# Neighbourhood-attention phase: deeper buffering of the softmax row sums and their reciprocals, with a new order of vector-engine work in each slot

A Trainium2 kernel in raw Bass, reviewed for correctness before it was run.

## The reference

~~~python
import jax, jax.numpy as jnp
from jax import lax
import numpy as np
D_MODEL = 1024
BATCH = 1
SEQ = 512
DEPTH = 1
DEC_BATCH = 1
DEC_SEQ = 512
PAST_LEN = 128
GRID_W = 64
HA = 4
DK_A = 128
DV_A = 128
CONV_K = 5
CHUNK = 64
HB = 8
DH_B = 64
WIN_ROWS = 8
WIN_COLS = 16
N_EXPERTS = 16
EC_FACTOR = 2
D_EXPERT = 2048
RMS_EPS = 1e-6
N_MOD = 6
A_QKV_W = HA * DK_A * 2 + HA * DV_A
A_Z_W = HA * DV_A
A_W = HA * DV_A
B_W = HB * DH_B
IN_WIDTHS = (A_QKV_W, A_Z_W, 2 * HA, 2 * HA, B_W, B_W, B_W, D_MODEL, D_MODEL)
IN_WIDTH = sum(IN_WIDTHS)
kernel_name = "hybrid_deltanet_natten_ec_moe_encoder"
def _rmsnorm(x, g):
    xf = x.astype(jnp.float32)
    y = xf * lax.rsqrt(jnp.mean(xf * xf, axis=-1, keepdims=True) + RMS_EPS)
    return (y * g.astype(jnp.float32)).astype(x.dtype)
def _l2norm(x):
    xf = x.astype(jnp.float32)
    return xf * lax.rsqrt(jnp.sum(xf * xf, axis=-1, keepdims=True) + 1e-6)
def _centred_dwconv(x, w):
    C = x.shape[-1]
    return lax.conv_general_dilated(
        x, w[:, None, :].astype(x.dtype), window_strides=(1,),
        padding=[(CONV_K // 2, CONV_K // 2)],
        dimension_numbers=("NWC", "WIO", "NWC"), feature_group_count=C)
def _gated_delta_chunked(q, k, v, g, beta):
    Bx, L, H, DK = q.shape
    DV = v.shape[-1]
    n = L // CHUNK
    def chunks(t):
        return t.reshape(Bx, n, CHUNK, H, t.shape[-1]).transpose(1, 0, 3, 2, 4)
    qc, kc, vc = chunks(q), chunks(k), chunks(v)
    gc = jnp.cumsum(g.reshape(Bx, n, CHUNK, H).transpose(1, 0, 3, 2), axis=-1)
    bc = beta.reshape(Bx, n, CHUNK, H).transpose(1, 0, 3, 2)
    incl = jnp.tril(jnp.ones((CHUNK, CHUNK), dtype=bool))
    strict = jnp.tril(jnp.ones((CHUNK, CHUNK), dtype=bool), -1)
    diff = gc[..., :, None] - gc[..., None, :]
    decay = jnp.where(incl, jnp.exp(jnp.where(incl, diff, 0.0)), 0.0)
    kk = jnp.einsum("nbhid,nbhjd->nbhij", kc, kc)
    lower = jnp.where(strict, bc[..., :, None] * kk * decay, 0.0)
    rhs = jnp.concatenate([vc * bc[..., None], kc * (bc * jnp.exp(gc))[..., None]], axis=-1)
    sol = lax.linalg.triangular_solve(lower + jnp.eye(CHUNK, dtype=lower.dtype), rhs,
                                      left_side=True, lower=True, unit_diagonal=True)
    u, w = sol[..., :DV], sol[..., DV:]
    qk = jnp.einsum("nbhid,nbhjd->nbhij", qc, kc) * decay
    def step(S, xs):
        q_i, k_i, u_i, w_i, qk_i, g_i = xs
        v_new = u_i - jnp.einsum("bhck,bhkv->bhcv", w_i, S)
        o = (jnp.einsum("bhck,bhkv->bhcv", q_i * jnp.exp(g_i)[..., None], S)
             + jnp.einsum("bhij,bhjv->bhiv", qk_i, v_new))
        g_last = g_i[..., -1:]
        S = (S * jnp.exp(g_last)[..., None]
             + jnp.einsum("bhck,bhcv->bhkv", k_i * jnp.exp(g_last - g_i)[..., None], v_new))
        return S, o
    S0 = jnp.zeros((Bx, H, DK, DV), jnp.float32)
    _, o = lax.scan(step, S0, (qc, kc, u, w, qk, gc))
    return o.transpose(1, 0, 3, 2, 4).reshape(Bx, L, H, DV)
def _deltanet_branch(qkv, z, beta_logit, alpha, a_log, dt_bias, conv_w, gn_w):
    Bx, L, _ = qkv.shape
    qkv = jax.nn.silu(_centred_dwconv(qkv, conv_w))
    q, k, v = jnp.split(qkv, [HA * DK_A, 2 * HA * DK_A], axis=-1)
    q = _l2norm(q.reshape(Bx, L, HA, DK_A)) * (DK_A ** -0.5)
    k = _l2norm(k.reshape(Bx, L, HA, DK_A))
    v = v.reshape(Bx, L, HA, DV_A).astype(jnp.float32)
    beta = jax.nn.sigmoid(beta_logit.astype(jnp.float32)).reshape(Bx, L, 2, HA)
    g = -jnp.exp(a_log.astype(jnp.float32)) * jax.nn.softplus(
        alpha.astype(jnp.float32).reshape(Bx, L, 2, HA) + dt_bias.astype(jnp.float32))
    flip = lambda t: jnp.flip(t, axis=1)
    o_f = _gated_delta_chunked(q, k, v, g[:, :, 0], beta[:, :, 0])
    o_b = flip(_gated_delta_chunked(flip(q), flip(k), flip(v), flip(g[:, :, 1]), flip(beta[:, :, 1])))
    o = o_f + o_b
    o = (o * lax.rsqrt(jnp.mean(o * o, axis=-1, keepdims=True) + RMS_EPS) * gn_w.astype(jnp.float32)
         * jax.nn.silu(z.astype(jnp.float32).reshape(Bx, L, HA, DV_A)))
    return o.reshape(Bx, L, A_W).astype(qkv.dtype)
def _neighbourhood_attention(q, k, v, rpb):
    Bx, L, _ = q.shape
    rows = L // GRID_W
    wr = min(WIN_ROWS, rows)
    shp = (Bx, rows, GRID_W, HB, DH_B)
    qg = q.reshape(shp) * (DH_B ** -0.5)
    kg = k.reshape(shp)
    vg = v.reshape(shp)
    cols = jnp.arange(GRID_W)
    col_idx = jnp.clip(cols - WIN_COLS // 2, 0, GRID_W - WIN_COLS)[:, None] + jnp.arange(WIN_COLS)
    col_off = col_idx - cols[:, None] + (WIN_COLS - 1)
    def row_block(i):
        r0 = jnp.clip(i - wr // 2, 0, rows - wr)
        kb = lax.dynamic_slice_in_dim(kg, r0, wr, axis=1)[:, :, col_idx]
        vb = lax.dynamic_slice_in_dim(vg, r0, wr, axis=1)[:, :, col_idx]
        qi = lax.dynamic_index_in_dim(qg, i, axis=1, keepdims=False)
        s = jnp.einsum("bjhd,brjchd->bhjrc", qi, kb).astype(jnp.float32)
        row_off = r0 + jnp.arange(wr) - i + (WIN_ROWS - 1)
        bias = rpb[:, row_off][:, :, col_off]
        s = s + jnp.transpose(bias, (0, 2, 1, 3)).astype(jnp.float32)[None]
        p = jax.nn.softmax(s.reshape(Bx, HB, GRID_W, wr * WIN_COLS), axis=-1).reshape(s.shape)
        return jnp.einsum("bhjrc,brjchd->bjhd", p.astype(vb.dtype), vb)
    o = lax.map(row_block, jnp.arange(rows))
    return jnp.transpose(o, (1, 0, 2, 3, 4)).reshape(Bx, L, B_W)
def _mixer(h, w_in, conv_w, a_log, dt_bias, gn_w, rpb, w_oa, w_ob, w_out):
    proj = h @ w_in
    split_points = np.cumsum(IN_WIDTHS)[:-1].tolist()
    qkv_a, z_a, beta_a, alpha_a, q_b, k_b, v_b, gate_a, gate_b = jnp.split(proj, split_points, axis=-1)
    o_a = _deltanet_branch(qkv_a, z_a, beta_a, alpha_a, a_log, dt_bias, conv_w, gn_w)
    o_b = _neighbourhood_attention(q_b, k_b, v_b, rpb)
    merged = jax.nn.sigmoid(gate_a) * (o_a @ w_oa) + jax.nn.sigmoid(gate_b) * (o_b @ w_ob)
    return merged @ w_out
def _expert_choice_moe(h, w_router, w_gate, w_up, w_down):
    Bx, L, D = h.shape
    T = Bx * L
    cap = EC_FACTOR * T // N_EXPERTS
    ht = h.reshape(T, D)
    probs = jax.nn.softmax((ht @ w_router).astype(jnp.float32), axis=-1)
    gates, idx = lax.top_k(probs.T, cap)
    def expert(args):
        idx_e, gate_e, wg, wu, wd = args
        xe = ht[idx_e]
        he = jax.nn.silu(xe @ wg) * (xe @ wu)
        return (he @ wd) * gate_e[:, None].astype(xe.dtype)
    ye = lax.map(expert, (idx, gates, w_gate, w_up, w_down))
    y = jnp.zeros_like(ht).at[idx.reshape(-1)].add(ye.reshape(-1, D))
    return y.reshape(Bx, L, D)
def _layer(x, c, w_ada, b_ada, norm1_g, w_in, conv_w, a_log, dt_bias, gn_w, rpb,
           w_oa, w_ob, w_out, norm2_g, w_router, w_gate, w_up, w_down):
    mod = (jax.nn.silu(c) @ w_ada + b_ada)[:, None, :]
    shift1, scale1, gate1, shift2, scale2, gate2 = jnp.split(mod, N_MOD, axis=-1)
    h = _rmsnorm(x, norm1_g) * (1 + scale1) + shift1
    x = x + gate1 * _mixer(h, w_in, conv_w, a_log, dt_bias, gn_w, rpb, w_oa, w_ob, w_out)
    h = _rmsnorm(x, norm2_g) * (1 + scale2) + shift2
    x = x + gate2 * _expert_choice_moe(h, w_router, w_gate, w_up, w_down)
    return x
def setup_inputs(seed: int = 0) -> dict:
    key = jax.random.key(seed)
    ks = jax.random.split(key, 24)
    nrm = lambda k, shp, s: jax.random.normal(k, shp, jnp.float32) * s
    dt = jnp.exp(jax.random.uniform(ks[10], (DEPTH, 2, HA), jnp.float32,
                                    minval=float(np.log(1e-3)), maxval=float(np.log(1e-1))))
    return {
        "x_prompt": nrm(ks[0], (BATCH, SEQ, D_MODEL), 1.0),
        "x_sample": nrm(ks[1], (DEC_BATCH, DEC_SEQ, D_MODEL), 1.0),
        "c_prompt": nrm(ks[2], (BATCH, D_MODEL), 1.0),
        "c_sample": nrm(ks[3], (DEC_BATCH, D_MODEL), 1.0),
        "w_ada": nrm(ks[4], (DEPTH, D_MODEL, N_MOD * D_MODEL), D_MODEL ** -0.5),
        "b_ada": nrm(ks[5], (DEPTH, N_MOD * D_MODEL), 0.02),
        "norm1_g": 1.0 + nrm(ks[6], (DEPTH, D_MODEL), 0.02),
        "w_in": nrm(ks[7], (DEPTH, D_MODEL, IN_WIDTH), D_MODEL ** -0.5),
        "conv_w": nrm(ks[8], (DEPTH, CONV_K, A_QKV_W), CONV_K ** -0.5),
        "a_log": jnp.log(jax.random.uniform(ks[9], (DEPTH, 2, HA), jnp.float32, minval=1.0, maxval=16.0)),
        "dt_bias": dt + jnp.log(-jnp.expm1(-dt)),
        "gn_w": 1.0 + nrm(ks[11], (DEPTH, DV_A), 0.02),
        "rpb": nrm(ks[12], (DEPTH, HB, 2 * WIN_ROWS - 1, 2 * WIN_COLS - 1), 0.02),
        "w_oa": nrm(ks[13], (DEPTH, A_W, D_MODEL), A_W ** -0.5),
        "w_ob": nrm(ks[14], (DEPTH, B_W, D_MODEL), B_W ** -0.5),
        "w_out": nrm(ks[15], (DEPTH, D_MODEL, D_MODEL), D_MODEL ** -0.5),
        "norm2_g": 1.0 + nrm(ks[16], (DEPTH, D_MODEL), 0.02),
        "w_router": nrm(ks[17], (DEPTH, D_MODEL, N_EXPERTS), D_MODEL ** -0.5),
        "w_gate": nrm(ks[18], (DEPTH, N_EXPERTS, D_MODEL, D_EXPERT), D_MODEL ** -0.5),
        "w_up": nrm(ks[19], (DEPTH, N_EXPERTS, D_MODEL, D_EXPERT), D_MODEL ** -0.5),
        "w_down": nrm(ks[20], (DEPTH, N_EXPERTS, D_EXPERT, D_MODEL), D_EXPERT ** -0.5),
        "final_g": 1.0 + nrm(ks[21], (D_MODEL,), 0.02),
    }
def reference(x_prompt, x_sample, c_prompt, c_sample, w_ada, b_ada, norm1_g, w_in, conv_w, a_log,
              dt_bias, gn_w, rpb, w_oa, w_ob, w_out, norm2_g, w_router, w_gate, w_up, w_down, final_g):
    def trunk(x, c):
        for l in range(DEPTH):
            x = _layer(x, c, w_ada[l], b_ada[l], norm1_g[l], w_in[l], conv_w[l], a_log[l], dt_bias[l],
                       gn_w[l], rpb[l], w_oa[l], w_ob[l], w_out[l], norm2_g[l], w_router[l],
                       w_gate[l], w_up[l], w_down[l])
        return _rmsnorm(x, final_g)
    y_prompt = trunk(x_prompt, c_prompt)
    y_sample = trunk(x_sample, c_sample)
    return (y_prompt, y_sample)
_drawn_inputs = setup_inputs
def setup_inputs(seed=0):
    import zlib
    import numpy as np
    out = dict(_drawn_inputs(seed))
    spreads = {}
    factors = {'norm1_g': 3.298, 'gn_w': 4.468, 'rpb': 7.283, 'norm2_g': 2.814, 'final_g': 2.756}
    for name, (base, spread) in spreads.items():
        noise = np.random.default_rng([zlib.crc32(name.encode()), seed]).standard_normal(out[name].shape)
        drawn = base * np.exp(spread * noise) if base else spread * noise
        out[name] = __import__('jax').numpy.asarray(drawn.astype(out[name].dtype))
    for name, factor in factors.items():
        out[name] = (out[name] * factor).astype(out[name].dtype)
    return out
~~~

## The kernel before

This version passed the check below.

Parts that the change does not touch are left out, as marked.

~~~python
from contextlib import ExitStack
import concourse.bass as bass
from concourse import mybir
F32 = mybir.dt.float32
F32R = mybir.dt.float32r
U32 = mybir.dt.uint32
ALU = mybir.AluOpType
ACT = mybir.ActivationFunctionType
AX_X = mybir.AxisListType.X
P = 128
D_MODEL = 1024
SEQ = 512
GROUPS = 2
TOK = GROUPS * SEQ
KD = D_MODEL // P
TPG = SEQ // P
NT = TOK // P
GRID_W = 64
ROWS = SEQ // GRID_W
HA = 4
DK = 128
CONV_K = 5
CHUNK = 64
NCHUNK = SEQ // CHUNK
HB = 8
DH = 64
PAIRS = HB * DH // P
WIN_ROWS = 8
WIN_COLS = 16
NE = 16
CAP = 2 * SEQ // NE
D_EXPERT = 2048
EPS = 1e-6
BIG = 1e30
A_W = HA * DK
OFF_Z = 3 * A_W
OFF_SMALL = 4 * A_W
OFF_QB = OFF_SMALL + 4 * HA
OFF_GA = OFF_QB + 3 * HB * DH
OFF_GB = OFF_GA + D_MODEL
ADA_BLOCK = 512
ADA_FIRST = 2 * D_MODEL // ADA_BLOCK
ADA_TILES = ADA_BLOCK // P
EARLY_TILES = (3 * HB * DH + 2 * D_MODEL) // P
GATE_TILE = 3 * HB * DH // P
BETA, CUM, ECUM, BECUM, EREST, LOGD, ETOT = range(7)
NQ = 8
VB, VN1, VC = 0, 16, 24
VROWS = 40
CROWS = 12 * CONV_K + 1
LEVELS = 6
WCOLS = 48
RPB_C = 2 * WIN_COLS - 1
RPB_R = 2 * WIN_ROWS - 1
RPB_FRONT = 15 * RPB_R + 7 + 8
RPB_RUN = WCOLS * RPB_R
RPB_LEN = RPB_FRONT + RPB_RUN
KEY_TILES = [(0, 2), (0, 3), (1, 4), (2, 4)]
BIAS_W = 896
# ... lines 60 to 78 left out
def shared_buffers(nc, ctx, outer):
    def sb(name, shape, dt=F32):
        return ctx.enter_context(nc.sbuf_tensor(name, shape, dt))
    m = {name: outer.enter_context(nc.sbuf_tensor(name, shape, F32))
# ... lines 83 to 92 left out
def first_buffers(nc, ctx, m):
    def sb(name, shape):
        return ctx.enter_context(nc.sbuf_tensor(name, shape, F32))
    def sem(name):
        return ctx.enter_context(nc.semaphore(name))
# ... lines 98 to 112 left out
def phase_prepare(nc, a, m, ps, first):
    with ExitStack() as ctx:
        def sb(name, shape, dt=F32):
            return ctx.enter_context(nc.sbuf_tensor(name, shape, dt))
        def sem(name):
            return ctx.enter_context(nc.semaphore(name))
# ... lines 119 to 172 left out
        with nc.Block() as block:
# ... lines 174 to 290 left out
            def _(act):
# ... lines 292 to 297 left out
                for t in range(NT):
                    if t % TPG == 0:
                        act.wait_ge(x_in[t // TPG], 16)
                    if t:
                        act.wait_ge(ssq_done, t)
                    act.activation(junk[:, :], xt[:, t, :], ACT.Square, accum_out=ssq[:, t:t + 1]).then_inc(ssq_done, 1)
                act.wait_ge(mul_ready, 2)
                for n in range(1, GROUPS * KD, 2):
# ... lines 306 to 330 left out
            def _(dve):
# ... lines 332 to 341 left out
                for t in range(NT):
                    dve.tensor_scalar(xt[:, t, :], xt[:, t, :], rinv[:, t:t + 1], None, ALU.mult).then_inc(xn_done, 1)
                for b in range(ADA_FIRST):
                    dve.wait_ge(modrow_ps, b + 1)
# ... lines 346 to 367 left out
                dve.wait_ge(nal_done, 1)
                dve.tensor_scalar(sp1[:, :, :], nal[:, :, :], 1.0, None, ALU.add).then_inc(al_done, 1)
                dve.wait_ge(nal_done, 2)
                st.do(dve.scalar_tensor_tensor(out=al[:, :, :], in0=al[:, :, :], scalar=0.0, in1=sp1[:, :, :],
                                               op0=ALU.max, op1=ALU.add))
                dve.wait_ge(act_step, 2)
                dve.scalar_tensor_tensor(out=tab[:, LOGD, :, :], in0=al[:, :, :], scalar=-1.0,
                                         in1=bcast(ealog[:, :], 1, NT), op0=ALU.mult, op1=ALU.mult).then_inc(logd_done, 1)
                st.do(dve.tensor_scalar(eb[:, :, :], eb[:, :, :], 1.0, None, ALU.add))
                st.do(dve.reciprocal(tab[:, BETA, :, :], eb[:, :, :]))
                dve.wait_ge(cum_ps, 1)
                for d in range(2):
# ... lines 380 to 392 left out
A_TILES = 4 * HA
PROJ_TILES = A_TILES + GATE_TILE
# ... lines 395 to 410 left out
def phase_project(nc, a, m, ps, conv_dram, early_dram, mod_dram, first):
    NU = PROJ_TILES * GROUPS
    NORMS = 2 * HA * GROUPS
    ADA_PIECES = 2 * KD
    wraw, w_in = first["wraw"], first["w_in"]
    with ExitStack() as ctx:
        def sb(name, shape, dt=F32):
            return ctx.enter_context(nc.sbuf_tensor(name, shape, dt))
        sems = []
        def sem(name):
            sems.append(nc.alloc_semaphore(name))
# ... lines 422 to 464 left out
        with nc.Block() as block:
# ... lines 466 to 622 left out
            def _(dve):
# ... lines 624 to 631 left out
                def convolve(u):
# ... lines 633 to 641 left out
                    w = [m["convT"][:, (3 * tap + b) * HA + h:(3 * tap + b) * HA + h + 1] for tap in range(CONV_K)]
                    st.do(dve.tensor_scalar(acc, pre[:, c % 2, 0:SEQ], w[0], None, ALU.mult))
                    for tap in range(1, CONV_K):
                        ins = dve.scalar_tensor_tensor(out=acc, in0=pre[:, c % 2, tap:tap + SEQ], scalar=w[tap], in1=acc,
# ... lines 646 to 657 left out
                for u in range(NU):
# ... lines 659 to 662 left out
                    if u == 2 * A_TILES + 1:
                        dve.wait_ge(norm_ps, NORMS)
                        ss = ps[:, 4, 0:2 * HA * NT].rearrange("p (h b t) -> p h b t", h=HA, b=2)
                        dve.tensor_scalar(msq[:, :, 0, :], ss[:, :, 0, :], EPS, float(DK), ALU.add, ALU.mult).then_inc(msq_done, 1)
                        dve.tensor_scalar(msq[:, :, 1, :], ss[:, :, 1, :], EPS, None, ALU.add).then_inc(msq_done, 1)
                        dve.wait_ge(brow_in, 16 * 8)
                        for half in range(2):
# ... lines 670 to 674 left out
def phase_deltanet(nc, a, m, ps, conv_dram, first):
    NU = HA * GROUPS
    LV = LEVELS - 1
# ... lines 678 to 681 left out
    HALVES = [slice(0, CHUNK), slice(CHUNK, P)]
    HW = TPG * CHUNK
    with ExitStack() as ctx:
        def sb(name, shape, dt=F32):
            return ctx.enter_context(nc.sbuf_tensor(name, shape, dt))
        sems = []
        def sem(name):
            sems.append(nc.alloc_semaphore(name))
# ... lines 690 to 771 left out
        with nc.Block() as block:
# ... lines 773 to 1068 left out
            def _(act):
# ... lines 1070 to 1090 left out
                def squares(n):
                    act.wait_ge(o_ps, n + 1)
                    for t in range(TPG):
                        if n * TPG + t:
                            act.wait_ge(osq_done, n * TPG + t)
                        if n >= 1:
                            act.wait_ge(mso_done, n)
                        act.activation(junk[:, :], ps[:, 3, t * P:(t + 1) * P], ACT.Square, accum_out=ssqo[:, t:t + 1]).then_inc(osq_done, 1)
                decay(0)
                channels(0)
# ... lines 1101 to 1227 left out
                                make_qn(n + 1)
                            if n >= 1:
                                gated_out(n - 1)
                    if more:
                        differences(n + 1)
                    for i in range(NCHUNK):
                        for d in range(2):
                            t, half = place(chunks(d)[i])
                            if i > 0:
                                dve.wait_ge(ws_ps[d], n * NC1 + i)
                                dve.tensor_tensor(vnew[d][half, t, :], vnew[d][half, t, :], ps[half, 5 + 2 * d, 0:P],
                                                  ALU.subtract).then_inc(vnew_done[d], 1)
                        for d in range(2):
                            c = chunks(d)[i]
                            if i < NC1:
                                dve.wait_ge(kv_ps[d], n * NC1 + i + 1)
                                kv = ps[:, 5 + 2 * d, P:2 * P]
                                if i == 0:
                                    dve.tensor_copy(state[d][:, 1, :], kv).then_inc(state_done[d], 1)
                                else:
                                    tt = n % GROUPS * TPG + c // 2
                                    dve.scalar_tensor_tensor(out=state[d][:, i + 1, :], in0=state[d][:, i, :],
                                                             scalar=tab[:, ETOT + c % 2, tt, head(n, d):head(n, d) + 1], in1=kv,
                                                             op0=ALU.mult, op1=ALU.add).then_inc(state_done[d], 1)
                        if more:
                            if i in (1, 2):
                                make_vb(n + 1, i - 1)
                            if i == 4:
                                make_x(n + 1, 0)
                            if i == 5:
                                make_qk(n + 1, 0)
                            if i == 6:
                                make_x(n + 1, 1)
                    if more:
                        make_qk(n + 1, 1)
                mean_square(NU - 1)
                normed_out(NU - 1)
                gated_out(NU - 1)
        nc.clear_and_free_semaphores(sems)
        nc.all_engine_barrier()
def phase_attention(nc, a, m, ps, early_dram, first):
    NW = PAIRS * GROUPS * 2 * TPG
    PER_PAIR = NW // PAIRS
    GTILES = 2 * KD
    GUNITS = GTILES * GROUPS
    TERMS = 3 * KD
    PER_SLOT = GUNITS * TERMS // NW
    KINDS = [(16, 48), (0, 48), (0, 32)]
    KIND_OF = [0, 1, 1, 2]
    KIND_AT = [0, 256, 640]
    hh, hl = m["hh"], m["hl"]
    rel, outside = first["rel"], first["outside"]
    with ExitStack() as ctx:
        def sb(name, shape, dt=F32):
            return ctx.enter_context(nc.sbuf_tensor(name, shape, dt))
        def sem(name):
            return ctx.enter_context(nc.semaphore(name))
        bias = sb("bias", [P, 2, BIAS_W])
        qk1 = sb("qk1", [P, 2, GROUPS, SEQ])
        both = first["cqkv"][:, :, :, :].rearrange("p i b c -> p (i b c)")
        qT = [both[:, 0:TOK].rearrange("p (g t) -> p g t", g=GROUPS), qk1[:, 0, :, :]]
        kT = [both[:, TOK:2 * TOK].rearrange("p (g t) -> p g t", g=GROUPS), qk1[:, 1, :, :]]
        vT = both[:, 2 * TOK:3 * TOK].rearrange("p (g t) -> p g t", g=GROUPS)
        vtok = sb("vtok", [P, GROUPS, TPG, P])
        sc = sb("scores", [P, 2, 3 * P])
        low = sb("low", [P, 2])
        pr = sb("pr", [P, 2, 3 * P])
        den = sb("den", [P, 2])
        rden = sb("rden", [P, 2])
        pT = sb("pT", [P, 2, 3 * P])
        otok = sb("otok", [P, GROUPS, TPG, P])
        wg = [first["cz"][:, :, :].rearrange("p i c -> p (i c)").rearrange("p (k c) -> p k c", k=KD), sb("wg1", [P, KD, P])]
        ghi = [sb(f"ghi{i}", [P, KD, P], F32R) for i in range(2)]
        glo = [sb(f"glo{i}", [P, KD, P], F32R) for i in range(2)]
        gst = [m["gate2"][:, g * SEQ:(g + 1) * SEQ] for g in range(GROUPS)]
        wg_in = [sem(f"wg_in{i}") for i in range(2)]
        ghi_done = sem("ghi_done")
        glo_done = sem("glo_done")
        gate_ps = sem("gate_ps")
        gate_sb = sem("gate_sb")
        gate_out = [sem(f"gate_out{g}") for g in range(GROUPS)]
        qk_in = [sem(f"qk_in{i}") for i in range(2)]
        v_in = sem("v_in")
        bias_done = sem("bias_done")
        vt_ps = sem("vt_ps")
        vtok_sb = sem("vtok_sb")
        s_ps = sem("s_ps")
        sc_done = sem("sc_done")
        low_done = sem("low_done")
        exp_done = sem("exp_done")
        pT_ps = sem("pT_ps")
        pT_sb = sem("pT_sb")
        pv_ps = sem("pv_ps")
        rden_done = sem("rden_done")
        otok_done = sem("otok_done")
        obT_ps = sem("obT_ps")
        ob_done = sem("ob_done")
        def unit(w):
            h, r = divmod(w, PER_PAIR)
            g, r = divmod(r, 2 * TPG)
            t, hp = divmod(r, 2)
            return h, g, hp, t
        def width(t):
            return (KEY_TILES[t][1] - KEY_TILES[t][0]) * P
        NPAIR = NW // 2
        PER_HEADS = PER_PAIR // 2
        OUT_AT = {}
        V_AT = {0: (0, 0), 1: (0, 1)}
        for h in range(PAIRS):
            OUT_AT[PER_HEADS * h + 6] = (h, 0)
            OUT_AT[PER_HEADS * h + 10] = (h, 1)
            if h + 1 < PAIRS:
                V_AT[PER_HEADS * h + 7] = (h + 1, 0)
                V_AT[PER_HEADS * h + 11] = (h + 1, 1)
        SLOTS = NPAIR + 3
        with nc.Block() as block:
            @block.sync
            def _(sp):
                w_in = a["w_in"].rearrange("a (k p) n -> p (a k) n", p=P)
                early_v = early_dram[0:GATE_TILE * P, :].rearrange("(b h p) (g t) -> b h p g t", p=P, b=3, g=GROUPS)
                def load_pair(h):
                    if h >= 2:
                        sp.wait_ge(s_ps, PER_PAIR * (h - 1))
                    sp.dma_start(qT[h % 2], early_v[0, h]).then_inc(qk_in[h % 2], 16)
                    sp.dma_start(kT[h % 2], early_v[1, h]).then_inc(qk_in[h % 2], 16)
                def load_v(h):
                    if h >= 1:
                        sp.wait_ge(vt_ps, GROUPS * h)
                    sp.dma_start(vT, early_v[2, h]).then_inc(v_in, 16)
                def load_gate(tile):
                    if tile >= 2:
                        sp.wait_ge(glo_done, tile - 1)
                    sp.dma_start(wg[tile % 2][:, :, :], w_in[:, :, OFF_GA + tile * P:OFF_GA + (tile + 1) * P]).then_inc(wg_in[tile % 2], 16)
                load_pair(0)
                load_gate(0)
                load_v(0)
# ... lines 1364 to 1387 left out
            def _(pe):
# ... lines 1389 to 1414 left out
                def turn_out(h, g):
                    pe.wait_ge(otok_done, PER_PAIR * h + (g + 1) * 2 * TPG)
                    pe.wait_ge(vtok_sb, min(GROUPS * (h + 1) + g, GROUPS * PAIRS))
                    if h + g:
# ... lines 1419 to 1432 left out
                def turn(w):
                    h, g, hp, t = unit(w)
                    pe.wait_ge(exp_done, w + 1)
                    if w >= 2:
                        pe.wait_ge(pT_sb, w - 1)
                    for i in range(width(t) // P):
                        mm = pe.transpose(ps[:, 4 + w % 2, i * P:(i + 1) * P], pr[:, w % 2, i * P:(i + 1) * P], ident)
                    mm.then_inc(pT_ps, 1)
                def values(w):
                    h, g, hp, t = unit(w)
                    k0, k1 = KEY_TILES[t]
                    pe.wait_ge(vtok_sb, GROUPS * h + g + 1)
                    pe.wait_ge(pT_sb, w + 1)
                    if w >= 4:
                        pe.wait_ge(otok_done, w - 3)
                    for i in range(k1 - k0):
                        mm = pe.matmul(ps[:, 6 + w // 2 % 2, w % 2 * DH:(w % 2 + 1) * DH], pT[:, w % 2, i * P:(i + 1) * P],
                                       vtok[:, g, k0 + i, hp * DH:(hp + 1) * DH], start=(i == 0), stop=(i == k1 - k0 - 1))
                    mm.then_inc(pv_ps, 1)
                for s in range(SLOTS):
                    if s < NPAIR:
                        scores(2 * s)
                        scores(2 * s + 1)
                    if s in V_AT:
                        turn_v(*V_AT[s])
                    if s < NPAIR:
                        gates(TERMS // 3)
                    if 1 <= s < NPAIR + 1:
                        turn(2 * s - 2)
                        turn(2 * s - 1)
                    if s < NPAIR:
                        gates(TERMS // 3)
                    if 2 <= s < NPAIR + 2:
                        values(2 * s - 4)
                        values(2 * s - 3)
                    if s in OUT_AT:
                        turn_out(*OUT_AT[s])
                    if s < NPAIR:
                        gates(TERMS // 3)
                assert not list(products)
            @block.scalar
            def _(act):
                gates_v = early_dram[GATE_TILE * P:, :].rearrange("(j p) t -> j p t", p=P)
                def split(tile):
                    act.wait_ge(wg_in[tile % 2], 16 * (tile // 2 + 1))
                    if tile >= 2:
                        act.wait_ge(gate_ps, GROUPS * (tile - 1))
                    act.activation(ghi[tile % 2][:, :, :], wg[tile % 2][:, :, :], ACT.Copy).then_inc(ghi_done, 1)
                def keep_gate(u):
                    tile, g = divmod(u, GROUPS)
                    act.wait_ge(gate_ps, u + 1)
                    if tile >= 1:
                        act.wait_ge(gate_out[g], 16 * tile)
                    act.activation(gst[g], ps[:, 1, :], ACT.Copy).then_inc(gate_sb, 1)
                    act.wait_ge(gate_sb, u + 1)
                    act.dma_start(gates_v[tile][:, g * SEQ:(g + 1) * SEQ], gst[g]).then_inc(gate_out[g], 16)
                def keep_probs(v):
                    h, g, hp, t = unit(v)
                    act.wait_ge(pT_ps, v + 1)
                    if v >= 2:
                        act.wait_ge(pv_ps, v - 1)
                    act.activation(pT[:, v % 2, 0:width(t)], ps[:, 4 + v % 2, 0:width(t)], ACT.Copy).then_inc(pT_sb, 1)
                def expose(w):
                    h, g, hp, t = unit(w)
                    act.wait_ge(low_done, w + 1)
                    if w >= 2:
                        act.wait_ge(pT_ps, w - 1)
                        act.wait_ge(rden_done, w - 1)
                    act.activation(pr[:, w % 2, 0:width(t)], sc[:, w % 2, 0:width(t)], ACT.Exp, scale=-1.0,
                                   bias=low[:, w % 2:w % 2 + 1],
                                   accum_out=den[:, w % 2:w % 2 + 1]).then_inc(exp_done, 1)
                split(0)
                for s in range(SLOTS):
                    if 1 <= s < NPAIR + 1:
                        keep_gate(s - 1)
                    if s in V_AT:
                        h, g = V_AT[s]
                        act.wait_ge(vt_ps, GROUPS * h + g + 1)
                        if h >= 1:
                            act.wait_ge(pv_ps, PER_PAIR * (h - 1) + (g + 1) * 2 * TPG)
                        act.activation(vtok[:, g, :, :], ps[:, 0, :], ACT.Copy).then_inc(vtok_sb, 1)
                    if 1 <= s < NPAIR + 1:
                        keep_probs(2 * s - 2)
                        keep_probs(2 * s - 1)
                    if s < NPAIR:
                        expose(2 * s)
                        expose(2 * s + 1)
                        if s % 2 == 0 and s // 2 + 1 < GTILES:
                            split(s // 2 + 1)
                for g in range(GROUPS):
                    act.wait_ge(gate_out[g], 16 * GTILES)
            @block.vector
            def _(dve):
                def split(tile):
                    dve.wait_ge(ghi_done, tile + 1)
                    dve.tensor_tensor(glo[tile % 2][:, :, :], wg[tile % 2][:, :, :], ghi[tile % 2][:, :, :].bitcast(F32),
                                      ALU.subtract).then_inc(glo_done, 1)
                def biased(w):
                    h, g, hp, t = unit(w)
                    n = width(t)
                    if g == 0 and t == 0:
                        dve.wait_ge(bias_done, 6 * h + 3 * (hp + 1))
                    dve.wait_ge(s_ps, w + 1)
                    if w >= 2:
                        dve.wait_ge(exp_done, w - 1)
                    at = KIND_AT[KIND_OF[t]]
                    dve.tensor_tensor(sc[:, w % 2, 0:n], ps[:, 2 + w % 2, 0:n], bias[:, hp, at:at + n],
                                      ALU.subtract).then_inc(sc_done, 1)
                    dve.wait_ge(sc_done, w + 1)
                    dve.tensor_reduce(low[:, w % 2:w % 2 + 1], sc[:, w % 2, 0:n], AX_X, ALU.min).then_inc(low_done, 1)
                def weighed(v):
                    h, g, hp, t = unit(v)
                    dve.wait_ge(pv_ps, v // 2 * 2 + 2)
                    dve.wait_ge(rden_done, v + 1)
                    if h >= 1 and v % (2 * TPG) == 0:
                        dve.wait_ge(obT_ps, GROUPS * (h - 1) + g + 1)
                    dve.tensor_scalar(otok[:, g, t, hp * DH:(hp + 1) * DH], ps[:, 6 + v // 2 % 2, v % 2 * DH:(v % 2 + 1) * DH],
                                      rden[:, v % 2:v % 2 + 1], None, ALU.mult).then_inc(otok_done, 1)
                def inverse(v):
                    dve.wait_ge(exp_done, v + 1)
                    if v >= 2:
                        dve.wait_ge(otok_done, v - 1)
                    dve.reciprocal(rden[:, v % 2:v % 2 + 1], den[:, v % 2:v % 2 + 1]).then_inc(rden_done, 1)
                split(0)
                for s in range(SLOTS):
                    if s < NPAIR:
                        biased(2 * s)
                        biased(2 * s + 1)
                    if 2 <= s < NPAIR + 2:
                        weighed(2 * s - 4)
                        weighed(2 * s - 3)
                    if 1 <= s < NPAIR + 1:
                        inverse(2 * s - 2)
                        inverse(2 * s - 1)
                    if s < NPAIR and s % 2 == 0 and s // 2 + 1 < GTILES:
                        split(s // 2 + 1)
                    if s in OUT_AT:
                        h, g = OUT_AT[s]
                        dve.wait_ge(obT_ps, GROUPS * h + g + 1)
                        dst = m["obT"][:, h, g * SEQ:(g + 1) * SEQ]
                        dve.tensor_copy(dst.rearrange("p (r c) -> p r c", r=ROWS),
                                        ps[:, 0, :].rearrange("p (c r) -> p r c", r=ROWS)).then_inc(ob_done, 1)
QUARTERS = 4
FW = D_EXPERT // QUARTERS
FT = FW // P
HALF = KD * FW // 2
TURNS = [("u", 0), ("g", 1), ("u", 1), ("d", 0), ("g", 2), ("u", 2), ("d", 1), ("g", 3), ("u", 3), ("d", 2), ("g", 0), ("d", 3)]
TURNS_LAST = TURNS[:10] + TURNS[11:]
RAW_SLOTS = 8
def load_half(eng, a, raw, raw_in, e, kind, n, half, slot, ahead=0):
    w = a[{"g": "w_gate", "u": "w_up", "d": "w_down"}[kind]].rearrange("a e (k p) n -> p (a e) k n", p=P)[:, ahead:]
    if kind == "d":
        k, k0 = FT // 2, n * FT + half * (FT // 2)
        src = w[:, bass.ds(e, 1), k0:k0 + k, :]
    else:
        k, k0 = KD // 2, half * (KD // 2)
        src = w[:, bass.ds(e, 1), k0:k0 + k, n * FW:(n + 1) * FW]
    eng.dma_start(raw[slot].rearrange("p (k n) -> p k n", k=k), src.rearrange("p e k n -> p (e k) n")).then_inc(raw_in[slot], 16)
def late_buffers(nc, ctx):
    def sb(name, shape, dt=F32):
        return ctx.enter_context(nc.sbuf_tensor(name, shape, dt))
    late = {}
    late["mergedT"] = sb("mergedT", [P, KD, TOK])
    late["gate1"] = sb("gate1", [P, GROUPS, D_MODEL])
    late["mul2row"] = sb("mul2row", [P, GROUPS, D_MODEL])
    late["shift2"] = sb("shift2", [P, GROUPS, D_MODEL])
    late["wout"] = sb("wout", [P, KD, D_MODEL])
    late["wr"] = sb("wr", [P, KD, NE])
    late["route_in"] = ctx.enter_context(nc.semaphore("route_in"))
    return late
def phase_merge(nc, a, m, ps, late, early_dram, mod_dram, x_in):
    JOBS = 2 * GROUPS
    with ExitStack() as ctx:
        def sb(name, shape, dt=F32):
            return ctx.enter_context(nc.sbuf_tensor(name, shape, dt))
        def sem(name):
            return ctx.enter_context(nc.semaphore(name))
        wj = [sb(f"wj{i}", [P, KD, P]) for i in range(2)]
        graw = [sb(f"graw{i}", [P, 2, TOK]) for i in range(2)]
        sig = sb("sig", [P, GROUPS, 2, SEQ])
        wide = sb("wide", [P, GROUPS, 2, SEQ])
        norm2 = sb("norm2", [P, D_MODEL])
        rows_in = sem("rows_in")
        mul2_done = sem("mul2_done")
        wj_in = [sem(f"wj_in{i}") for i in range(2)]
        graw_in = [sem(f"graw_in{i}") for i in range(2)]
        wide_ps = sem("wide_ps")
        sig_done = sem("sig_done")
        wide_done = sem("wide_done")
        merged_done = sem("merged_done")
        with nc.Block() as block:
            @block.sync
            def _(sp):
                gates_v = early_dram[GATE_TILE * P:, :].rearrange("(b j p) t -> p b j t", p=P, b=2)
                w_oa = a["w_oa"].rearrange("a (k p) n -> p (a k) n", p=P)
                w_ob = a["w_ob"].rearrange("a (k p) n -> p (a k) n", p=P)
                def vector(i, count, g=0, groups=1):
                    return bass.AP(mod_dram.tensor, (g * 6 + i) * D_MODEL, [[0, count], [6 * D_MODEL, groups], [1, D_MODEL]])
                for jj in range(KD // 2):
                    for i in range(2):
                        sp.wait_ge(wide_done, jj * (2 * JOBS) + 4 * (i + 1))
# ... lines 1634 to 1700 left out
def phase_route(nc, a, m, ps, late, x2_dram, h2_dram, raw, raw_in, x_in):
    NR = GROUPS * NE
    xt = m["hT"]
    with ExitStack() as ctx:
        def sb(name, shape, dt=F32):
            return ctx.enter_context(nc.sbuf_tensor(name, shape, dt))
        def sem(name):
            return ctx.enter_context(nc.semaphore(name))
# ... lines 1709 to 1716 left out
        ex = sb("ex", [P, NT, NE])
        den = sb("den_r", [P, NT])
        rden = sb("rden_r", [P, NT])
        probs = sb("probs", [P, TPG, GROUPS, NE])
        work = sb("work", [NR, 2, SEQ])
# ... lines 1722 to 1728 left out
        ROUTE_LOADS = 6 * 16
# ... lines 1730 to 1744 left out
        ex_done = sem("ex_done")
        rden_done = sem("rden_done_r")
        probs_done = sem("probs_done")
        probsT_ps = sem("probsT_ps")
        top_step = sem("top_step")
        pick_ps = sem("pick_ps")
        with nc.Block() as block:
# ... lines 1752 to 1840 left out
            def _(act):
                for t in range(NT + 1):
                    if t < NT:
                        act.wait_ge(x2_done, t + 1)
                        if t:
                            act.wait_ge(ssq_done, t)
                        act.activation(junk[:, :], xt[:, t, :], ACT.Square, accum_out=ssq[:, t:t + 1]).then_inc(ssq_done, 1)
                        act.wait_ge(h2T_ps, t + 1)
                        if t >= 2:
# ... lines 1850 to 1852 left out
                    if t >= 1:
                        v = t - 1
                        act.wait_ge(negmax_done, v + 1)
                        act.activation(ex[:, v, :], ps[:, 6 + v % 2, 0:NE], ACT.Exp, bias=negmax[:, v:v + 1],
                                       accum_out=den[:, v:v + 1]).then_inc(ex_done, 1)
            @block.vector
            def _(dve):
                def softmax_tail(v):
                    dve.wait_ge(logit_ps, v + 1)
                    dve.tensor_reduce(negmax[:, v:v + 1], ps[:, 6 + v % 2, 0:NE], AX_X, ALU.max, negate=True).then_inc(negmax_done, 1)
                    dve.wait_ge(ex_done, v + 1)
                    dve.reciprocal(rden[:, v:v + 1], den[:, v:v + 1]).then_inc(rden_done, 1)
                    dve.wait_ge(rden_done, v + 1)
                    dve.tensor_scalar(probs[:, v % TPG, v // TPG, :], ex[:, v, :], rden[:, v:v + 1], None,
                                      ALU.mult).then_inc(probs_done, 1)
                dve.wait_ge(late["route_in"], ROUTE_LOADS)
# ... lines 1869 to 1894 left out
                dve.wait_ge(sel_const, 8)
                st.do(dve.tensor_scalar(idxf[:, :], idx[:, :], first[:, 0:1], None, ALU.add))
                st.did(dve.tensor_tensor(spread[:, 0, :, :], bcast(vals[:, :], 1, GROUPS), own[:, :, :], ALU.mult))
                st.do(dve.tensor_tensor(spread[:, 1, :, :], bcast(idxf[:, :], 1, GROUPS), own[:, :, :], ALU.mult))
# ... lines 1899 to 1903 left out
def phase_experts(nc, a, m, ps, x2_dram, h2_dram, raw, raw_in):
    NH = 2 * len(TURNS)
    PART_SLOTS, AHEAD = 6, 4
    FIRST = 2
    at = {turn: 2 * i for i, turn in enumerate(TURNS)}
    with ExitStack() as ctx:
        def sb(name, shape, dt=F32):
            return ctx.enter_context(nc.sbuf_tensor(name, shape, dt))
        def sem(name):
            return ctx.enter_context(nc.semaphore(name))
# ... lines 1914 to 1954 left out
        with nc.Block() as block:
# ... lines 1956 to 1966 left out
            def _(pool):
                def gather(e_tok, count):
                    pool.tensor_copy(tok_g[:, :], m["token"][:, e_tok]).then_inc(tok_ready, 1)
                    pool.wait_ge(tok_ready, count)
                    pool.sem_inc(gather_go, 1)
                    pool.indirect_dma_start(out=xe[:, :], out_offset=None, in_=h2_dram[:, :],
                                            in_offset=bass.IndirectOffsetOnAxis(ap=tok_g[:, 0:1], axis=0)).then_inc(xe_in, 16)
                prime(pool, ye_free)
                gather(slice(0, 1), 1)
                def body(e, last):
# ... lines 1977 to 1985 left out
                    pool.indirect_dma_start(out=x2_dram[:, :], out_offset=bass.IndirectOffsetOnAxis(ap=tok_s[:, 0:1], axis=0),
                                            in_=ye[:, :], in_offset=None, compute_op=ALU.add).then_inc(scattered, 16)
                    pool.wait_ge(scattered, e * 16 + 16)
                    pool.sem_inc(ye_free, 1)
# ... lines 1990 to 2070 left out
            def _(act):
# ... lines 2072 to 2089 left out
                def body(e, last):
                    count = 2 * len(turns(last))
                    for x in range(count):
                        kind, n, half = piece(last, x)
                        before = turns(last)[x // 2 - 1] if half == 0 and x > 0 else (None, 0)
                        if before[0] == "g":
                            number = 1 + e * QUARTERS + (before[1] or QUARTERS)
                            silu(before[1], number, e, x - 1)
                        t = {("u", 1): 0, ("g", 2): 1, ("g", 3): 2, ("g", 0): 3}.get((kind, n)) if half == 1 else None
                        if last and half == 0 and (kind, n) == ("d", 3):
                            t = 3
                        if t is not None:
                            act.wait_ge(hidT_ps, 1 + e * QUARTERS + t + 1)
                            if t >= 2:
# ... lines 2104 to 2116 left out
            def _(dve):
# ... lines 2118 to 2132 left out
                def body(e, last):
                    count = 2 * len(turns(last))
                    for x in range(count):
                        kind, n, half = piece(last, x)
                        if half == 0 and x > 0:
                            before = turns(last)[x // 2 - 1]
                            if before[0] == "u":
# ... lines 2140 to 2143 left out
                                dve.tensor_tensor(hid[:, n0 % 2, :], sg[:, n0 % 2, :], ps[:, 2 * (n0 % 2) + 1, :],
                                                  ALU.mult).then_inc(hid_done, 1)
                        t = {("u", 1): 0, ("g", 2): 1, ("g", 3): 2, ("g", 0): 3}.get((kind, n)) if half == 1 else None
                        if last and half == 0 and (kind, n) == ("d", 3):
                            t = 3
                        if t is not None:
                            dve.wait_ge(hidT_high, e * QUARTERS + t + 1)
                            dve.tensor_tensor(hidT[:, t % 2, 1, :, :].rearrange("p f c -> p (f c)"), ps[:, 4, :],
# ... lines 2152 to 2164 left out
def phase_finish(nc, a, m, x2_dram, y):
    with ExitStack() as ctx:
        def sb(name, shape, dt=F32):
            return ctx.enter_context(nc.sbuf_tensor(name, shape, dt))
        def sem(name):
            return ctx.enter_context(nc.semaphore(name))
# ... lines 2171 to 2183 left out
        with nc.Block() as block:
# ... lines 2185 to 2196 left out
            def _(act):
                for t in range(NT):
                    act.wait_ge(x3_in[t], 16)
                    if t:
                        act.wait_ge(ssq_done, t)
                    act.activation(junk[:, :], x3[:, t, :], ACT.Square, accum_out=ssq[:, t:t + 1]).then_inc(ssq_done, 1)
            @block.gpsimd
            def _(pool):
# ... lines 2205 to 2219 left out
def build(nc, a, y):
    x2_dram = nc.dram_tensor("x2_dram", (TOK, D_MODEL), F32).ap()
    h2_dram = nc.dram_tensor("h2_dram", (TOK, D_MODEL), F32).ap()
    mod_dram = nc.dram_tensor("mod_dram", (GROUPS, 6 * D_MODEL), F32).ap()
    conv_dram = nc.dram_tensor("conv_dram", (4 * A_W, TOK), F32).ap()
    early_dram = nc.dram_tensor("early_dram", (EARLY_TILES * P, TOK), F32).ap()
    with ExitStack() as outer:
        ps = outer.enter_context(nc.psum_tensor("ps", [P, 8, 512], F32))
        m = {}
        for name, shape, dt in (("ident", [P, P], F32), ("neghalf", [P, 16], F32), ("gate2", [P, D_MODEL], F32),
                                ("gates", [P, NE], F32), ("token", [P, NE], U32)):
            m[name] = outer.enter_context(nc.sbuf_tensor(name, shape, dt))
        raw_in = [outer.enter_context(nc.semaphore(f"raw_in_e{i}")) for i in range(RAW_SLOTS)]
        x_in = outer.enter_context(nc.semaphore("x_in_r"))
        with ExitStack() as front:
# ... lines 2235 to 2237 left out
            with ExitStack() as ctx:
                first = first_buffers(nc, ctx, m)
                phase_prepare(nc, a, m, ps, first)
                m["hh"], m["hl"] = [ctx.enter_context(nc.sbuf_tensor(name, [P, KD, TOK], F32R)) for name in ("h_high", "h_low")]
# ... lines 2242 to 2250 left out
def kernel(**inputs):
# ... lines 2252 to 2263 left out
    a = {n: nc.dram_tensor(f"in_{n}", v.shape, mybir.dt.from_np(v.dtype), kind="ExternalInput").ap()
         for n, v in arrays.items()}
    y = nc.dram_tensor("out_y", (TOK, D_MODEL), F32, kind="ExternalOutput").ap()
    build(nc, a, y)
    r = run(nc, [{f"in_{n}": v for n, v in arrays.items()}], core_ids=[0])
    got = r.results[0]["out_y"]
    return got[None, :SEQ], got[None, SEQ:]
~~~

## The change

The change gives `den` and `rden` four columns instead of two, indexed by unit modulo 4, and relaxes the matching waits from two units back to four. The vector engine can then issue `inverse` before `weighed` in each slot, so a reciprocal no longer sits behind the evacuation of the value matmuls. The scalar engine's `expose` no longer waits for the reciprocal of two units earlier, which shortens the chain from scores through exponentials to values.

~~~diff
--- before.py
+++ after.py
@@ -1291,10 +1291,10 @@
         vtok = sb("vtok", [P, GROUPS, TPG, P])
         sc = sb("scores", [P, 2, 3 * P])
         low = sb("low", [P, 2])
         pr = sb("pr", [P, 2, 3 * P])
-        den = sb("den", [P, 2])
-        rden = sb("rden", [P, 2])
+        den = sb("den", [P, 4])
+        rden = sb("rden", [P, 4])
         pT = sb("pT", [P, 2, 3 * P])
         otok = sb("otok", [P, GROUPS, TPG, P])
         wg = [first["cz"][:, :, :].rearrange("p i c -> p (i c)").rearrange("p (k c) -> p k c", k=KD), sb("wg1", [P, KD, P])]
         ghi = [sb(f"ghi{i}", [P, KD, P], F32R) for i in range(2)]
@@ -1496,12 +1496,13 @@
                     h, g, hp, t = unit(w)
                     act.wait_ge(low_done, w + 1)
                     if w >= 2:
                         act.wait_ge(pT_ps, w - 1)
-                        act.wait_ge(rden_done, w - 1)
+                    if w >= 4:
+                        act.wait_ge(rden_done, w - 3)
                     act.activation(pr[:, w % 2, 0:width(t)], sc[:, w % 2, 0:width(t)], ACT.Exp, scale=-1.0,
                                    bias=low[:, w % 2:w % 2 + 1],
-                                   accum_out=den[:, w % 2:w % 2 + 1]).then_inc(exp_done, 1)
+                                   accum_out=den[:, w % 4:w % 4 + 1]).then_inc(exp_done, 1)
                 split(0)
                 for s in range(SLOTS):
                     if 1 <= s < NPAIR + 1:
                         keep_gate(s - 1)
@@ -1546,25 +1547,25 @@
                     dve.wait_ge(rden_done, v + 1)
                     if h >= 1 and v % (2 * TPG) == 0:
                         dve.wait_ge(obT_ps, GROUPS * (h - 1) + g + 1)
                     dve.tensor_scalar(otok[:, g, t, hp * DH:(hp + 1) * DH], ps[:, 6 + v // 2 % 2, v % 2 * DH:(v % 2 + 1) * DH],
-                                      rden[:, v % 2:v % 2 + 1], None, ALU.mult).then_inc(otok_done, 1)
+                                      rden[:, v % 4:v % 4 + 1], None, ALU.mult).then_inc(otok_done, 1)
                 def inverse(v):
                     dve.wait_ge(exp_done, v + 1)
-                    if v >= 2:
-                        dve.wait_ge(otok_done, v - 1)
-                    dve.reciprocal(rden[:, v % 2:v % 2 + 1], den[:, v % 2:v % 2 + 1]).then_inc(rden_done, 1)
+                    if v >= 4:
+                        dve.wait_ge(otok_done, v - 3)
+                    dve.reciprocal(rden[:, v % 4:v % 4 + 1], den[:, v % 4:v % 4 + 1]).then_inc(rden_done, 1)
                 split(0)
                 for s in range(SLOTS):
                     if s < NPAIR:
                         biased(2 * s)
                         biased(2 * s + 1)
+                    if 1 <= s < NPAIR + 1:
+                        inverse(2 * s - 2)
+                        inverse(2 * s - 1)
                     if 2 <= s < NPAIR + 2:
                         weighed(2 * s - 4)
                         weighed(2 * s - 3)
-                    if 1 <= s < NPAIR + 1:
-                        inverse(2 * s - 2)
-                        inverse(2 * s - 1)
                     if s < NPAIR and s % 2 == 0 and s // 2 + 1 < GTILES:
                         split(s // 2 + 1)
                     if s in OUT_AT:
                         h, g = OUT_AT[s]
~~~

## The check

The check is the build for the chip, then a run in the instruction-level simulator with its race detector on. The run must end, and the outputs must be finite and agree with the reference within bounds. The ways it can end:

A. it passes
B. a data race: two accesses to the same memory (SBUF, PSUM or DRAM) that nothing orders, a PSUM bank conflict among them
C. a semaphore race: a wait that different increments can meet, or an increment or clear that is not ordered with a wait and can change what the wait sees
D. deadlock or hang: instructions wait on each other for ever, whether the build finds the cycle, the simulator stops, or the run times out
E. NaN or inf turns up in an output or on the way
F. wrong values: finite, but they differ from the reference by more than the check allows
G. a read of memory that was never written or still holds another tile's data, or an access out of bounds
H. the build refuses the kernel: no space, an operand or instruction that the hardware rules do not allow, or a check of the builder such as low-precision accumulation
I. the chip stops the program with an error

## The review, before the run

Sizes: NW = 64 units, PER_PAIR = 16, NPAIR = 32, SLOTS = 35. In slot s the vector engine now runs biased(2s, 2s+1), inverse(2s-2, 2s-1), weighed(2s-4, 2s-3). The scalar engine runs keep_probs(2s-2, 2s-1), then expose(2s, 2s+1).

**`den`.** `expose(w)` writes column w%4, last read by inverse(w-4). `act.wait_ge(rden_done, w - 3)` covers that read. It also covers the earlier write, because inverse(w-4) waited for `exp_done`. `inverse(v)` reads after `exp_done >= v+1`. Safe.

**`rden`.** `inverse(v)` overwrites column v%4, last read by weighed(v-4). `dve.wait_ge(otok_done, v - 3)` is exactly that instruction's increment. For v = 2s-2 and 2s-1 the readers are weighed(2s-6) and weighed(2s-5), both issued in slot s-1. The move ahead of `weighed` therefore cannot block on itself. With the old `v - 1` wait it would have. `weighed` still waits `rden_done >= v+1`. All four index sites use modulo 4.

**Buffers still two deep.**
- `pr[w%2]` is protected by `pT_ps >= w-1`, which stays under `w >= 2`.
- `sc` and `low` are protected by `exp_done >= w-1` in `biased`.
- `pT` is protected by `pv_ps >= v-1`.
- None of these used the removed `rden_done` wait.

**Deadlock.** In vector slot s, inverse needs `exp_done` up to 2s, that is expose(2s-1) in scalar slot s-1. biased(2s+1) already required `exp_done >= 2s` in the same slot, so no new edge appears. expose(2s+1) needs `rden_done >= 2s-2`, that is inverse(2s-3) in vector slot s-1. At the start, units 0 to 3 skip the waits, and inverse(4) in slot 3 needs weighed(0) from slot 2. At the end, slot 32 runs inverse(62, 63) and slot 33 runs weighed(62, 63). Each semaphore still gets 64 increments.

**Least trusted place: PSUM banks 6 and 7.** values(w) for even w waits only `otok_done >= w-3`, which covers weighed(w-4). weighed(w-3) reads other columns of the same bank. The Trainium skill's PSUM page says disjoint columns of one bank and quadrant still collide.

Take values(2s-4) in PE slot s against weighed(2s-7) in vector slot s-2.
- Before, an explicit chain closed this. inverse(2s-3) waited `otok_done >= 2s-4`, expose(2s-1) waited for that inverse, and turn(2s-1) preceded values.
- Now expose(2s-1) asks only for inverse(2s-5), which is issued before weighed(2s-7). That chain is gone.
- What remains is turn(2s-1) waiting `exp_done >= 2s`, expose(2s-1) waiting `low_done >= 2s`, and biased(2s-1) in vector slot s-1, later in the vector queue than weighed(2s-7).

This orders the pair if a later vector completion implies the earlier ones. The same page calls the vector queue strict FIFO. The kernel already needs in-order completion for its counts: the two `weighed` calls in a slot increment `otok_done` with no wait on that semaphore between them, and waits name exact values. A detector that accepts those counts should accept this path. In time, a whole biased pair and an exponential lie between the two accesses.

**Bank 0 and `otok`.** turn_out(h, 0) in slot 8h+6 needs weighed(16h+7) from slot 8h+5. turn_out(h, 1) in slot 8h+10 needs weighed(16h+15) from slot 8h+9. The `obT_ps` wait before `otok` is overwritten is unchanged.

**Space, shapes and numerics.** The two tiles grow by 16 bytes per partition in total. All operands stay [P, 1] fp32 starting at partition 0, and each column is written before it is read. The arithmetic is unchanged.

Chances: A 89%, B 6%, C 1%, D 1%, E 0.5%, F 0.5%, G 0.5%, H 1%, I 0.5%.

Forecast: A

## The result

The version failed with a data race.

~~~text
PsumBankConflict: PSUM bank conflict (core 0): PE WRITE(ps) and the earlier DVE READ(ps) both use PSUM bank 7, partitions 0-31, and nothing orders them: the earlier instruction is DVE instruction #1069 and engine PE is only synchronized with DVE instructions through #1068. Two engines may not access one 2048-byte PSUM bank within the same 32-partition quadrant at the same time, reads included and whether or not their bytes overlap (here partitions 0-127 on DVE and 0-127 on PE): the bank is one single-ported RAM per partition and the hardware does not arbitrate. On trn2 the NEFF runs to completion and NRT reports TRAINIUM_NC_ERROR_TYPE_PSUM_COLLISION (NRT_EXEC_COMPLETED_WITH_ERR, code 1004), a colliding read can return corrupted data and a colliding Activation or DVE write is mostly dropped; measured for every pairing of a PE write, an Activation read or write and a DVE read or write in one block, clean across quadrants and across banks. Order the two with a semaphore wait, or put them on different banks. (neuron-cc's scheduler fences such pairs, in a pass concourse does not run; Tile serializes the accesses to each PSUM bank.)
Prior Instruction I-12421 : DVE TensorScalarPtr wait:S[rden_done]>=60 out=[dt.float32@otok_set+704:[[1024, 128], [1, 64]]] in=[dt.float32@ps_set+3648:[[4096, 128], [1, 64]], dt.float32@rden_set+3:[[4, 128], [1, 1]]] op0=AluOpType.mult reverse0=False op1=AluOpType.bypass reverse1=False apply_transpose=False is_tensor_scalar_addr=False is_scalar_tensor_tensor=False is_tensor_tensor_scan=False negate_second_output=False  update:S[otok_done]++1
Current Instruction I-10996 :  PE Matmult wait:S[otok_done]>=59 out=[dt.float32@ps_set+3584:[[4096, 128], [1, 64]]] in=[dt.float32@vtok_set+768:[[1024, 128], [1, 64]], dt.float32@pT_set:[[768, 128], [1, 128]]] start_tensor_calc=True stop_tensor_calc=False tile_size=(128, 128) tile_position=(0, 0) 
~~~

## The repair

A later version passed the same check. Against the failing version:

~~~diff
--- before.py
+++ after.py
@@ -1438,19 +1438,19 @@
                     for i in range(width(t) // P):
                         mm = pe.transpose(ps[:, 4 + w % 2, i * P:(i + 1) * P], pr[:, w % 2, i * P:(i + 1) * P], ident)
                     mm.then_inc(pT_ps, 1)
                 def values(w):
                     h, g, hp, t = unit(w)
                     k0, k1 = KEY_TILES[t]
                     pe.wait_ge(vtok_sb, GROUPS * h + g + 1)
                     pe.wait_ge(pT_sb, w + 1)
                     if w >= 4:
-                        pe.wait_ge(otok_done, w - 3)
+                        pe.wait_ge(otok_done, w // 2 * 2 - 2)
                     for i in range(k1 - k0):
                         mm = pe.matmul(ps[:, 6 + w // 2 % 2, w % 2 * DH:(w % 2 + 1) * DH], pT[:, w % 2, i * P:(i + 1) * P],
                                        vtok[:, g, k0 + i, hp * DH:(hp + 1) * DH], start=(i == 0), stop=(i == k1 - k0 - 1))
                     mm.then_inc(pv_ps, 1)
                 for s in range(SLOTS):
                     if s < NPAIR:
                         scores(2 * s)
                         scores(2 * s + 1)
                     if s in V_AT:
~~~

## Why

**Which instructions.** The PE instruction waits `S[otok_done]>=59`. In `values`, the line `pe.wait_ge(otok_done, w - 3)` gives 59 for w = 62. Its output at `ps_set+3584` is 7 × 512, which is bank 7, column 0, as `6 + w // 2 % 2` and `w % 2 * DH` give for 62.

The DVE instruction waits `S[rden_done]>=60`, so it is `weighed(59)`. It reads `ps_set+3648`, the second 64 columns of bank 7, and `rden_set+3`, and 59 % 4 = 3. The pair is therefore `weighed(59)` reading and `values(62)` writing the same bank in different columns.

**The thin wait.** `values(62)` waits for 59 increments of `otok_done`, which ends with `weighed(58)`. `weighed(59)` makes the sixtieth. That matches "only synchronized with DVE instructions through #1068" with #1069 as the reader. This line was already there, and before the change it was enough only because another path covered the gap.

**The path before the change.** Vector slot 31 ran biased(62, 63), weighed(58, 59), inverse(60, 61). `inverse(61)` waited `otok_done >= 60`, which is `weighed(59)`. `expose(63)` waited `rden_done >= 62`, which is `inverse(61)`. `turn(63)` in PE slot 32 waited `exp_done >= 64`, and `values(62)` comes in PE slot 33. The pair was ordered.

**After the change.** `act.wait_ge(rden_done, w - 3)` makes `expose(63)` wait only for 60, which is `inverse(59)` from vector slot 30. That is before `weighed(59)` in slot 31. The move of `inverse` ahead of `weighed` and its relaxed wait `v - 3` also take away what `inverse(61)` proved.

In slots up to 32 a second path still holds. PE slot s runs `turn(2s-1)` before `values(2s-4)`. That turn depends on `biased(2s-1)` from vector slot s-1, later in the queue than `weighed(2s-7)` from slot s-2.

`values(62)` runs in PE slot 33, where `if 1 <= s < NPAIR + 1:` with NPAIR = 32 is false, so no turn runs. The last turn, `turn(63)` in slot 32, reaches back only to `biased(63)`. That stands in the opening pair of vector slot 31, ahead of `weighed(59)`. Of the waits shown, nothing else on the PE reaches further: `turn_out(3, 0)` in slot 30 asks for 56, and `pT_sb >= 63` leads through the same `turn` and `expose` steps. Unit 62 is the one even unit that falls in the drain.

**The repair.** `pe.wait_ge(otok_done, w // 2 * 2 - 2)` asks for 60 at w = 62, so `weighed(59)` has finished first. For even w it is one more than `w - 3`. For odd w it is the same number, as with 63, where both give 60. Each write into a bank now waits for both readers of the pair that last used it, so this cures the cause. It also makes every other even unit independent of the indirect path. It adds no cycle: `values(2s-4)` needs weighed(2s-7) from vector slot s-2, whose own wait on the value matmuls is met by values from PE slot s-2. The four columns of `den` and `rden`, their relaxed waits and the new order stay, and the repaired version passed.

**Not settled.** The run shows one message. That the earlier even units were accepted through the `biased` path is counted from the code and agrees with the first report falling at unit 62. Some PE lines are left out and might give those units further ordering.

## On a chip

The Trainium skill's PSUM page says a TensorE write and a VectorE read on one bank and quadrant at the same time raise a collision error (status 1004), and that colliding reads mostly return wrong data even at disjoint columns. So the fault can do harm on a chip if the two accesses overlap in time, with `weighed(59)` then feeding bad values into `otok`. Whether they would overlap in a given run is not shown.

## The review in hindsight

The review found the right place. It named banks 6 and 7 as least trusted, saw that for even w the wait leaves `weighed(w-3)` open, wrote down the exact pair values(2s-4) against weighed(2s-7), and saw the old chain go. It still gave B only 6%.

The step that failed is "What remains is turn(2s-1) waiting `exp_done >= 2s`". That assumed a turn in every PE slot that runs values. The guards differ: `1 <= s < NPAIR + 1` for turn and `2 <= s < NPAIR + 2` for values. At s = 33 the step names turn(65), which does not exist. Putting 33 into the formula leaves `turn(63)`, then `biased(63)`, which stands ahead of `weighed(59)` in vector slot 31.

The account of the old chain has the same gap, since it names expose(65) there. The old order at the end came through `inverse(61)` and `expose(63)`. The review traced slots 32 and 33 for deadlock but not for the bank.

## What to carry to other kernels

When a change relaxes a wait or reorders one engine's queue, list the other pairs of accesses that the old wait ordered by accident, and look first at PSUM banks that several units share. A wait before writing a bank should count every reader of that bank, disjoint columns included. When an ordering rests on a neighbouring pipeline stage, evaluate it in the first and last slots with real numbers, because that stage may already have stopped there.
